# A change to a kernel

A Trainium2 kernel in raw Bass. Each change is traced through the code before it is run; then its result is given, and at the end why.

## The inputs

From the reference program:

~~~python
D_MODEL = 1024
BATCH = 1
SEQ = 2048
DEPTH = 2
GRID_W = 64
CTX_LEN = 256
HEAD_DIM = 64
N_Q_HEADS = 12
N_KV_HEADS = 4
Q_PER_KV = N_Q_HEADS // N_KV_HEADS
ATTN_W = N_Q_HEADS * HEAD_DIM
KV_W = N_KV_HEADS * HEAD_DIM
ROPE_THETA = 10000.0
ROPE_PAIRS = HEAD_DIM // 4
Q_BLOCK = 128
N_FGROUPS = 4
FGROUP_W = 64
FNET_W = N_FGROUPS * FGROUP_W
EVEN_MIX_W = ATTN_W + FNET_W
EVEN_IN_W = 2 * ATTN_W + 2 * KV_W + 2 * FNET_W
EVEN_SPLITS = [ATTN_W, 2 * ATTN_W, 2 * ATTN_W + KV_W, 2 * ATTN_W + 2 * KV_W, 2 * ATTN_W + 2 * KV_W + FNET_W]
MLSTM_HEADS = 4
MLSTM_HEAD_DIM = 256
MLSTM_W = MLSTM_HEADS * MLSTM_HEAD_DIM
CHUNK = 128
N_GATES = 4 * MLSTM_HEADS
ODD_IN_W = 5 * MLSTM_W + N_GATES
ODD_SPLITS = [MLSTM_W, 2 * MLSTM_W, 3 * MLSTM_W, 4 * MLSTM_W, 5 * MLSTM_W]
N_EVEN = (DEPTH + 1) // 2
N_ODD = DEPTH // 2
ALPHA = (2.0 * DEPTH) ** 0.25
BETA = (8.0 * DEPTH) ** -0.25
EPS = 1e-6
kernel_name = 'hybrid_gqa_fnet_mlstm_prefix_dit'
_drawn_inputs = setup_inputs
def setup_inputs(seed: int = 0) -> dict:
    key = jax.random.key(seed)
    ks = jax.random.split(key, 17)
    nrm = lambda k, shape, std: jax.random.normal(k, shape, jnp.float32) * std
    lin = jnp.linspace(3.0, 6.0, MLSTM_HEADS, dtype=jnp.float32)
    zer = jnp.zeros((MLSTM_HEADS,), jnp.float32)
    gate_base = jnp.concatenate([zer, lin, zer, lin])
    return {
        'x': nrm(ks[0], (BATCH, SEQ, D_MODEL), 1.0),
        'c': nrm(ks[1], (BATCH, D_MODEL), 1.0),
        'ctx': nrm(ks[2], (BATCH, CTX_LEN, D_MODEL), 1.0),
        'c_ctx': nrm(ks[3], (D_MODEL,), 1.0),
        'ada_w': nrm(ks[4], (DEPTH, D_MODEL, 3 * D_MODEL), 0.5 * D_MODEL ** -0.5),
        'ada_b': nrm(ks[5], (DEPTH, 3 * D_MODEL), 0.02),
        'post_ln_gain': 1.0 + nrm(ks[6], (DEPTH, D_MODEL), 0.02),
        'post_ln_bias': nrm(ks[7], (DEPTH, D_MODEL), 0.02),
        'even_w_in': nrm(ks[8], (N_EVEN, D_MODEL, EVEN_IN_W), D_MODEL ** -0.5),
        'even_q_gain': 1.0 + nrm(ks[9], (N_EVEN, HEAD_DIM), 0.02),
        'even_k_gain': 1.0 + nrm(ks[10], (N_EVEN, HEAD_DIM), 0.02),
        'even_f_gain': 1.0 + nrm(ks[11], (N_EVEN, N_FGROUPS, FGROUP_W), 0.02),
        'even_w_fmix': nrm(ks[12], (N_EVEN, N_FGROUPS, FGROUP_W, FGROUP_W), FGROUP_W ** -0.5),
        'even_w_out': nrm(ks[13], (N_EVEN, EVEN_MIX_W, D_MODEL), BETA * EVEN_MIX_W ** -0.5),
        'odd_w_in': nrm(ks[14], (N_ODD, D_MODEL, ODD_IN_W), D_MODEL ** -0.5),
        'odd_gate_bias': gate_base + nrm(ks[15], (N_ODD, N_GATES), 0.1),
        'odd_w_out': nrm(ks[16], (N_ODD, MLSTM_W, D_MODEL), BETA * MLSTM_W ** -0.5),
    }
def setup_inputs(seed=0):
    import zlib
    import numpy as np
    out = dict(_drawn_inputs(seed))
    spreads = {}
    factors = {'even_q_gain': 8.0, 'even_k_gain': 8.0, 'even_f_gain': 21.807}
    for name, (base, spread) in spreads.items():
        noise = np.random.default_rng([zlib.crc32(name.encode()), seed]).standard_normal(out[name].shape)
        drawn = base * np.exp(spread * noise) if base else spread * noise
        out[name] = __import__('jax').numpy.asarray(drawn.astype(out[name].dtype))
    for name, factor in factors.items():
        out[name] = (out[name] * factor).astype(out[name].dtype)
    return out
~~~

## The kernel

This version passes the check below. Parts that the changes do not touch are left out, as marked.

~~~python
from contextlib import ExitStack
import numpy as np
import concourse.bass as bass
from concourse import mybir
F32 = mybir.dt.float32
F32R = mybir.dt.float32r
ALU = mybir.AluOpType
ACT = mybir.ActivationFunctionType
AX = mybir.AxisListType
P = 128
D = 1024
KD = D // P
SEQ, CTX = 2048, 256
T = SEQ + CTX
NT = T // P
CT = CTX // P
LT = SEQ // P
GRID_W = 64
HD = 64
NQ, NKV = 12, 4
QPK = NQ // NKV
QW, KVW, FW = NQ * HD, NKV * HD, 256
MH, MD = 4, 256
W0_COLS = 2560
W1_COLS = 5 * D
CH = 512
# ... lines 27 to 33 left out
    def __init__(self, nc):
        self.nc, self.stack, self.all, self.sems = nc, ExitStack(), ExitStack(), []
    def sb(self, name, shape, dt=F32):
        return self.stack.enter_context(self.nc.sbuf_tensor(name, shape, dt))
    def ps(self, name, shape=(P, 512)):
        return self.stack.enter_context(self.nc.psum_tensor(name, list(shape), F32))
    def sem(self, name, count=None):
        new = [self.nc.alloc_semaphore(name if count is None else f"{name}{i}") for i in range(count or 1)]
        self.sems += new
        return new[0] if count is None else new
# ... lines 44 to 55 left out
    def __init__(self, eng, sem, base=0):
        self.eng, self.sem, self.base, self.n = eng, sem, base, 0
    def did(self, ins):
        ins.then_inc(self.sem, 1)
        self.n += 1
    def wait(self):
        self.eng.wait_ge(self.sem, self.base + self.n)
class Modulation:
    def __init__(self, nc, m, tag, a, s, chunks, nbuf, nacc):
        self.nc, self.a, self.s, self.chunks, self.nbuf, self.nacc = nc, a, s, chunks, nbuf, nacc
        self.pieces = [(l, c, h) for l, c in chunks for h in range(2)]
        self.turns = [c < 4 for l, c in chunks]
        self.sil, self.sel = m.sb(tag + "sil", [P, KD, 32]), m.sb(tag + "sel", [P, 34])
        self.wbuf, self.bias = m.sb(tag + "w", [P, nbuf, KD // 2, CH]), m.sb(tag + "bias", [1, 2, CH])
        self.rows, self.grow = m.sb(tag + "rows", [P, CH]), m.sb(tag + "grow", [2, CH])
        self.acc = [m.ps(tag + f"acc{i}") for i in range(nacc)]
        self.pcol, self.prow = m.ps(tag + "pcol"), m.ps(tag + "prow")
        self.ld, self.b_ld, self.const = m.sem(tag + "ld", nbuf), m.sem(tag + "b_ld", 2), m.sem(tag + "const")
        self.mm, self.out, self.col_mm, self.row_mm = (m.sem(tag + x) for x in ("mm", "acc_out", "col_mm", "row_mm"))
        self.row_out, self.stored, self.done = m.sem(tag + "row_out"), m.sem(tag + "stored"), m.sem(tag + "done")
    def load(self, eng, i):
        l, c, h = self.pieces[i]
        if i >= self.nbuf:
            eng.wait_ge(self.mm, i - self.nbuf + 1)
        src = self.a["ada_w"][l, h * 512:(h + 1) * 512, c * CH:(c + 1) * CH]
        eng.dma_start(self.wbuf[:, i % self.nbuf], src.rearrange("(k p) n -> p k n", p=P)).then_inc(self.ld[i % self.nbuf], 16)
        if h == 0:
            n = i // 2
            if n >= 2:
                eng.wait_ge(self.mm, 2 * n - 2)
            eng.dma_start(self.bias[:, n % 2, :], self.a["ada_b"][l:l + 1, c * CH:(c + 1) * CH]).then_inc(self.b_ld[n % 2], 16)
# ... lines 87 to 176 left out
def split_mm(nc, out, s_hi, s_lo, m_hi, m_lo, start, stop):
    nc.tensor.matmul(out, s_hi, m_hi, start=start, stop=False)
    nc.tensor.matmul(out, s_hi, m_lo, start=False, stop=False)
    return nc.tensor.matmul(out, s_lo, m_hi, start=False, stop=stop)
def projections(nc, m, a, s, keep, layer):
    L0 = layer == 0
# ... lines 183 to 191 left out
    K, RING, NST, NACC, PIECES, NX = len(steps), 2, 3, 3, 2, 3
    by_act = [c == 0 or (L0 and c >= GATED) for c, _ in steps]
    KP = KD // PIECES
    mod = keep["mod"]
    hall = m.sb(tag + "hall", [P, KD, NT, P])
    h_hi, h_lo = m.sb(tag + "h_hi", [P, RING, KD, P], F32R), m.sb(tag + "h_lo", [P, RING, KD, P], F32R)
    wst = m.sb(tag + "wst", [P, KP, CH])
    whi, wlo = m.sb(tag + "whi", [P, 2, KD, CH], F32R), m.sb(tag + "wlo", [P, 2, KD, CH], F32R)
    stage = m.sb(tag + "stage", [P, NST, NAR if L0 else CH])
    x = m.sb(tag + "x", [P, NX, D])
    stats, mv, rstd = m.sb(tag + "stats", [P, 2, 2, 6]), m.sb(tag + "mv", [P, 2, 2]), m.sb(tag + "rstd", [P, 2, 1])
    half, eps, warm = m.sb(tag + "half", [P, 1]), m.sb(tag + "eps", [P, 1]), m.sb(tag + "warm", [P, 1])
    tp = [m.ps(tag + f"tp{i}", (P, 2, 512)) for i in range(2)]
# ... lines 205 to 218 stand in the diff
    hi_done, lo_done, mm_done = m.sem(tag + "hi"), m.sem(tag + "lo"), m.sem(tag + "mm")
    out_done, out_act, stored, warm_done = m.sem(tag + "out"), m.sem(tag + "out_act"), m.sem(tag + "stored", NST), m.sem(tag + "warm_d")
    w1_ld, w1_hi, w1_lo = m.sem(tag + "w1_ld"), m.sem(tag + "w1_hi"), m.sem(tag + "w1_lo")
    w1_st = hall[:, 0:KP, NT - 4:, :].rearrange("p k t n -> p k (t n)")
    def evicted(eng, k):
        if by_act[k]:
            eng.wait_ge(out_act, sum(by_act[:k + 1]))
        else:
            eng.wait_ge(out_done, k + 1 - sum(by_act[:k + 1]))
    def staged_out(eng, n):
# ... lines 229 to 236 stand in the diff
        @block.sync
        def _(sp):
            def load_x(n):
# ... lines 240 to 244 left out
            for k, (c, t) in enumerate(steps):
# ... lines 246 to 249 left out
                if not L0 and c == 0:
                    sp.wait_ge(g_out, t + 1)
                    sp.dma_start(s["graw"][:, t * P:(t + 1) * P], gst[:, t % 2, :]).then_inc(g_stored[t % 2], 16)
# ... lines 253 to 261 left out
        def _(act):
            def load_w(j):
                c, i = divmod(j, PIECES)
                src = w_src[i * KP * P:(i + 1) * KP * P, c * CH:(c + 1) * CH].rearrange("(k p) n -> p k n", p=P)
# ... lines 266 to 271 left out
            def split_w(j):
# ... lines 273 to 281 left out
                nc.scalar.activation(whi[:, c % 2, part, :], wst[:], ACT.Copy).then_inc(w_hi, 1)
            def modulate(n):
                staged_out(act, n)
                act.wait_ge(tr_done, n + 1)
                for k in range(KD // 2, KD):
                    ins = nc.scalar.activation(hall[:, k, n, :], tp[n % 2][:, k // 4, (k % 4) * P:(k % 4 + 1) * P],
                                               ACT.Identity, bias=mod[:, layer, 0, n, k:k + 1], scale=mod[:, layer, 1, n, k:k + 1])
                ins.then_inc(hf_act, 1)
            def high(k):
                c, t = steps[k]
                act.wait_ge(hf_dve, t + 1)
# ... lines 293 to 316 stand in the diff
                if k + 1 < K:
                    high(k + 1)
                if c == 0 and t + 2 < NT:
                    modulate(t + 2)
                if by_act[k]:
                    act.wait_ge(mm_done, k + 1)
                    if k >= NST:
                        act.wait_ge(stored[k % NST], 16 * (k // NST))
# ... lines 325 to 330 stand in the diff
                elif c >= GATED:
                    act.wait_ge(mm_done, k + 1)
# ... lines 333 to 341 left out
        def _(pool):
            nc.gpsimd.memset(half[:], -0.5).then_inc(ready, 1)
            nc.gpsimd.memset(eps[:], EPS).then_inc(ready, 1)
            pool.wait_ge(ready, 2)
            def inverse_deviation(n):
                pool.wait_ge(var_done, n + 1)
                nc.gpsimd.tensor_tensor(rstd[:, n % 2, :], mv[:, n % 2, 1:2], eps[:], ALU.add).then_inc(ready, 1)
                pool.wait_ge(ready, n + 3)
                nc.gpsimd.tensor_tensor(rstd[:, n % 2, :], rstd[:, n % 2, :], half[:], ALU.pow).then_inc(rstd_done, 1)
            def low_w(j):
                c, i = divmod(j, PIECES)
                part = slice(i * KP, (i + 1) * KP)
                pool.wait_ge(w_ld, 16 * max(j, 1))
                pool.wait_ge(w_hi, max(j, 1))
                nc.gpsimd.tensor_tensor(wlo[:, c % 2, part, :], wst[:], whi[:, c % 2, part, :].bitcast(F32), ALU.subtract).then_inc(w_lo, 1)
# ... lines 357 to 366 stand in the diff
                    low_w(2)
            for j in range(3, PIECES * NCH):
# ... lines 369 to 439 left out
        def _(pe):
            def turned(n):
# ... lines 442 to 450 left out
            for k, (c, t) in enumerate(steps):
# ... lines 452 to 457 left out
                for i in range(KD):
                    if k == first_of[c] and i % KP == 0:
                        piece_low(pe, PIECES * c + i // KP)
                    mm = split_mm(nc, acc[k % NACC][:], h_hi[:, r, i, :], h_lo[:, r, i, :], whi[:, c % 2, i, :], wlo[:, c % 2, i, :], i == 0, i == KD - 1)
# ... lines 462 to 472 stand in the diff
    if not (isinstance(n, int) and n <= 0):
        eng.wait_ge(sem, base + n)
def over_turns(eng, count, before, body, after=None):
# ... lines 476 to 485 left out
def tile(fn, count, n, p, v, step):
    q = (p + step) % 2
    w = v + (p + step - q) // 2
# ... lines 489 to 495 stand in the diff
    rope = m.sb("hd_rope", [P, NR_RAW, 2, 32])
    table = m.sb("hd_table", [P, 2, 2, 4, 32])
    sq = m.sb("hd_sq", [P, NS, HD])
    ss, rs = m.sb("hd_ss", [P, 2, NS]), m.sb("hd_rs", [P, 2, NS])
    eps, half = m.sb("hd_eps", [P, NS]), m.sb("hd_half", [P, NS])
# ... lines 501 to 503 left out
    un = m.sb("hd_un", [P, 2, FW])
    g4, gf = m.sb("hd_g4", [P, 4, 32]), m.sb("hd_gf", [P, FW])
    qhi, qlo = m.sb("hd_qhi", [P, 2, 2, NPAIR // 2, P], F32R), m.sb("hd_qlo", [P, 2, 2, NPAIR // 2, P], F32R)
    rows = m.sb("hd_rows", [P, T // 2], F32R)
    tq = [m.ps(f"hd_tq{i}", (P, 2, 512)) for i in range(2)]
    tk = m.ps("hd_tk")
    gain_ld, fgain_ld, ld, v_ld = m.sem("hd_gain_ld"), m.sem("hd_fgain_ld"), m.sem("hd_ld", NR_RAW), m.sem("hd_v_ld")
    fixed_done, g_done, gf_done, table_done = (m.sem("hd_" + x) for x in ("fixed", "g", "gf", "table_done"))
# ... lines 512 to 515 left out
    stored, un_stored = m.sem("hd_stored", 2), m.sem("hd_un_stored", 2)
    mod = Modulation(nc, m, "hm_", a, s, [(0, 4), (0, 5)] + [(1, c) for c in range(6)], 2, 1)
    PIECES = len(mod.pieces)
    three = lambda t: t[:, :, 0:NPAIR // 2 * P].rearrange("p b (i n) -> p b i n", n=P)
    four = lambda t: t[:].rearrange("p (h n) -> p h n", n=P)
    with nc.Block() as block:
        @block.sync
        def _(sp):
            def load(n):
                sp.dma_start(raw[:, n % NR_RAW, :], s["proj0"][n * P:(n + 1) * P, 0:C_GATE]).then_inc(ld[n % NR_RAW], 16)
                sp.dma_start(rope[:, n % NR_RAW], a["rope"][n * P:(n + 1) * P]).then_inc(ld[n % NR_RAW], 16)
            def store(n):
# ... lines 528 to 530 left out
                for e in range(2):
                    for w, part in enumerate((qhi, qlo)):
                        sp.dma_start(pairs[e, w, :, :, n * P:(n + 1) * P],
                                     part[e * HD:(e + 1) * HD, n % 2].rearrange("p b i n -> p (b i) n").bitcast(F32)).then_inc(stored[n % 2], 16)
# ... lines 535 to 540 stand in the diff
            for n in range(NT):
                if n + 1 < PIECES:
                    mod.load(sp, n + 1)
                if n:
                    store(n - 1)
                if n + NR_RAW < NT:
                    sp.wait_ge(sq_done, n + 1)
                    sp.wait_ge(px_done, 2 * n + 2)
                    sp.wait_ge(un_done, NU * (n + 1))
# ... lines 550 to 724 left out
def attention(nc, m, a, s, keep, kres, vres, tag, q0, nq, nb, nk):
    W = nq * P
    NP, NB = nk // 2, QPK * nb
    LAT = NP > 1
    TOTAL = NKV * NB
    RING, QB = 6, 2 if LAT else TOTAL
# ... lines 731 to 733 left out
    NS = len(spans)
    NX = nq * NS
# ... lines 736 to 760 left out
    stored = m.sem(tag + "stored", 2)
# ... lines 762 to 767 left out
        V = NB // 2
# ... lines 769 to 781 left out
    with nc.Block() as block:
# ... lines 783 to 789 left out
            def load(n, p):
                h = n // nb
                cols = bass.ds((q0 + (n % nb) * nq) * P, W)
                sp.dma_start(qa[:, p, :].bitcast(F32), s["q"][bass.ds(h, 1), :, cols].rearrange("h p n -> p (h n)")).then_inc(q_ld[p], 16)
                sp.dma_start(qb[0:HD, p, :].bitcast(F32), s["q"][bass.ds(h, 1), 0:HD, cols].rearrange("h p n -> p (h n)")).then_inc(q_ld[p], 16)
# ... lines 795 to 895 left out
            def add(n, p, i):
                dve.wait_ge(e_done, n * NP + IN_DVE[i + 1] + 1)
                if i == 0:
                    if not (fixed(n) and n == 0):
                        dve.wait_ge(comb_done, n)
                    V.tensor_tensor(acc_d[:], e[:, pair(p, 0)], e[:, pair(p, 1)], ALU.add).then_inc(add_d, 1)
                else:
                    dve.wait_ge(add_d, n * 2 + i)
                    V.tensor_tensor(acc_d[:], acc_d[:], e[:, pair(p, IN_DVE[i + 1])], ALU.add).then_inc(add_d, 1)
# ... lines 905 to 945 left out
        def _(pe):
# ... lines 947 to 1025 left out
            if LAT:
                for j in range(NP - C, NP):
                    values(NKV - 1, n, 1, j)
                folded(n, 1)
            else:
                values(NKV - 1, n, n, 0)
# ... lines 1032 to 1168 stand in the diff
    t0 = 0 if L0 else CT
    N = NT - t0
    whi, wlo = out_weights.whi, out_weights.wlo
    x_src = a["x"] if L0 else s["x1"]
# ... lines 1173 to 1182 left out
    stats, mv, rstd, half = m.sb(tag + "stats", [P, 2, 6]), m.sb(tag + "mv", [P, 2]), m.sb(tag + "rstd", [P, 1]), m.sb(tag + "half", [P, 1])
# ... lines 1184 to 1187 left out
    mm_done, chain, var_done, rstd_done = m.sem(tag + "mm"), m.sem(tag + "chain"), m.sem(tag + "var"), m.sem(tag + "rstd_d")
    nrm_done, fin_done, stored, ready, h_sum = m.sem(tag + "nrm"), m.sem(tag + "fin"), m.sem(tag + "stored", 2), m.sem(tag + "ready"), m.sem(tag + "hsum")
    acc_out = m.sem(tag + "acc_out")
    first = lambda n: isinstance(n, int) and n == 0
    with nc.Block() as block:
# ... lines 1193 to 1223 left out
            def high_part(n, p, v):
                act.wait_ge(tr_done, n + 1)
                if not (isinstance(n, int) and n < 2):
                    act.wait_ge(mm_done, n - 1)
                nc.scalar.activation(y_hi[:, p], tp[p][:].rearrange("p a (k n) -> p (a k) n", n=P), ACT.Copy).then_inc(hi_done, 1)
# ... lines 1229 to 1263 left out
        def _(dve):
            K = 3
# ... lines 1266 to 1313 left out
        def _(pe):
            def products(n, p):
# ... lines 1316 to 1318 left out
                for h in range(2):
                    for k in range(KD):
                        mm = split_mm(nc, acc[p][:, h, :], y_hi[:, p, k, :], y_lo[:, p, k, :], whi[:, k, h * CH:(h + 1) * CH], wlo[:, k, h * CH:(h + 1) * CH], k == 0, k == KD - 1)
                mm.then_inc(mm_done, 1)
            def turned(n, p, v):
# ... lines 1324 to 1332 left out
            over_turns(pe, N, lambda: turned(0, 0, 0), body)
    m.end()
def gate_rows(nc, m, a, s, keep, cols, dec):
# ... lines 1336 to 1341 stand in the diff
    tp = [m.ps(f"gr_tp{i}") for i in range(2)]
    ld, ready, v_done, soft = m.sem("gr_ld"), m.sem("gr_ready"), m.sem("gr_v"), m.sem("gr_soft", 2)
    sums_done, small_ld, small_done, cols_ld = m.sem("gr_sums"), m.sem("gr_small_ld"), m.sem("gr_small"), m.sem("gr_cols_ld")
# ... lines 1345 to 1347 left out
    DIR = (slice(0, MH), slice(32, 32 + MH))
    FW_, BW_ = slice(0, 32), slice(32, R)
    end = (slice(P - 1, P), slice(0, 1))
    with nc.Block() as block:
# ... lines 1352 to 1359 stand in the diff
                sp.dma_start(tot[DIR[d], :], cum[d][:, end[d]]).then_inc(small_ld, 16)
                sp.dma_start(amax[DIR[d], :], cmax[d][:, end[d]]).then_inc(small_ld, 16)
# ... lines 1362 to 1366 left out
            for d in range(2):
                sp.dma_start(s["dec"][d * MH:(d + 1) * MH, :], decr[DIR[d], :]).then_inc(dec_stored, 16)
            sp.wait_ge(dec_stored, 32)
            sp.dma_start(dec[:], s["dec"].rearrange("r c -> (r c)").unsqueeze(0).broadcast_to([P, 2 * MH * NT])).then_inc(dec_ld, 16)
            for d in range(2):
                sp.wait_ge(big_done, d + 1)
                sp.dma_start(s["mrow"][d * MH:(d + 1) * MH, :].rearrange("h (c n) -> (h c) n", n=P), big[d][:]).then_inc(m_stored, 16)
            sp.wait_ge(m_stored, 32)
            sp.wait_ge(dec_ld, 16)
        @block.gpsimd
# ... lines 1377 to 1386 stand in the diff
                nc.scalar.activation(tmp[d][:], tmp[d][:], ACT.Exp, scale=-1.0).then_inc(soft[d], 1)
            for d in range(2):
# ... lines 1389 to 1393 left out
            for d in range(2):
                for t, sc in ((wgt[d], 1.0), (itr[d], 1.0), (low[d], -1.0)):
                    n += 1
                    act.wait_ge(arg_done, n)
                    nc.scalar.activation(t[:], t[:], ACT.Exp, scale=sc).then_inc(exp_done, 1)
        @block.vector
        def _(dve):
            c = Steps(dve, v_done)
            V = nc.vector
# ... lines 1403 to 1416 stand in the diff
                V.tensor_copy(itr[d][:, 0:1], cum[d][:, end[d]]).then_inc(sums_done, 1)
            dve.wait_ge(small_ld, 64)
            dve.wait_ge(ready, 9)
            for dst, src in ((tot_t, tot), (amax_t, amax)):
# ... lines 1421 to 1430 left out
            V.tensor_tensor(decr[:], m_in[:], m_last[:], ALU.subtract).then_inc(small_done, 1)
# ... lines 1432 to 1439 left out
            for d in range(2):
                dve.wait_ge(tr_done, d + 1)
                src = tp[d][:, 0:NQT * HC].rearrange("p (q r) -> p q r", q=NQT)
# ... lines 1443 to 1453 left out
def mlstm(nc, m, a, s, keep, cols, dec, out_weights):
    VC, RING, NVW = MD + 2, 3, 3
# ... lines 1456 to 1472 left out
    ld = [[m.sem(f"ml_ld{d}{p}") for p in range(2)] for d in range(2)]
# ... lines 1474 to 1477 left out
    stored = [m.sem(f"ml_stored{i}") for i in range(RING)]
# ... lines 1479 to 1482 left out
    NC, NU = len(ctx_units), len(units)
    fresh = [v < TURNS // 2 for v, *_ in units]
    before = [sum(fresh[:u]) for u in range(NU + 1)]
# ... lines 1486 to 1494 left out
            def load(d, p, c, latent):
                rows = slice(c * P, (c + 1) * P)
                sp.dma_start(kb[:, d, p, :], s["proj1"][rows, C1_K:C1_K + D]).then_inc(ld[d][p], 16)
                if latent:
                    sp.dma_start(qb[:, d, p, :], s["proj1"][rows, C1_Q:C1_Q + D]).then_inc(ld[d][p], 16)
                    sp.dma_start(bound[:, d, p], s["mrow"][d * MH:(d + 1) * MH, rows].unsqueeze(0).broadcast_to([P, MH, P])).then_inc(ld[d][p], 16)
                sp.dma_start(vb[:, d, p, :, 0:MD], s["proj1"][rows, C1_V:C1_V + D].rearrange("p (h n) -> p h n", n=MD)).then_inc(ld[d][p], 16)
# ... lines 1502 to 1690 left out
def laid_out(x, c, ctx, c_ctx, ada_w, ada_b, post_ln_gain, post_ln_bias, even_w_in, even_q_gain, even_k_gain,
# ... lines 1692 to 1703 left out
    mix = np.zeros((2, P, P), even_w_fmix.dtype)
    for g in range(4):
        o = (g % 2) * HD
        mix[g // 2, o:o + HD, o:o + HD] = even_w_fmix[0, g]
    a["fmix"] = mix
    a["w_out0"], a["w_out1"] = even_w_out[0], odd_w_out[0]
# ... lines 1710 to 1718 stand in the diff
    return {n: np.ascontiguousarray(np.asarray(v)) for n, v in a.items()}
def tables():
    t = {"ident": np.eye(P)}
    t["mod_sel"] = np.concatenate([np.tile(np.eye(32)[:, 0:2], (4, 1)), np.eye(P)[:, 0:1] * (np.arange(32) < 2)], 1)
# ... lines 1723 to 1731 left out
    for name, length in (("dft_lat", SEQ), ("dft_ctx", CTX)):
        R = length // P
        p, r, mm = np.arange(P)[:, None, None], np.arange(R)[None, :, None], np.arange(P)[None, None, :]
# ... lines 1735 to 1742 left out
def program(nc, a, out):
# ... lines 1744 to 1769 left out
    attention(nc, m, a, s, keep, kres, vres, "ac_", 0, CT, 1, CT)
    m.end()
# ... lines 1772 to 1785 stand in the diff
    gate_rows(nc, m, a, s, keep, cols, dec)
    m.end()
    mlstm(nc, m, a, s, keep, cols, dec, out_weights)
# ... lines 1789 to 1804 left out
~~~

## The check

Each version is built for the chip and then run in the instruction-level simulator with its race detector on. The run must end, and the outputs must be finite and agree with the reference within bounds. A version can fail by a data race, a semaphore race, a deadlock, NaN or inf, wrong values, a read of memory that it has not written, or a refusal by the build. The simulator fills memory that was never written with NaN and refuses most reads of bytes that still belong to an earlier tile. The race detector takes semaphore waits and drains, with what follows from them, as order. Queue order serves between TensorE's matmuls and transposes, except in the row-tile case below; on another engine it does not order a compute instruction's write after an earlier compute instruction's read, whatever the distance. It also counts as data races, when nothing orders them, two engines on one PSUM bank and 32-partition quadrant, reads included; two matmuls from different row tiles of one tiling mode into one bank and quadrant; and two Pool instructions in which different Q7 cores both read or both write the same 16 partitions, the cores being counted from each operand's start partition. A wait on an engine's compute instruction covers its earlier compute instructions. Most reads of SBUF or PSUM bytes last written under another tensor's name are refused, padding included.

## Change 1, to the kernel above

~~~diff
--- before.py
+++ after.py
@@ -205,14 +205,12 @@
     acc = [m.ps(tag + f"acc{i}") for i in range(NACC)]
     if not L0:
         sg = m.sb(tag + "sg", [P, CH])
-        wg_hi, wg_lo = m.sb(tag + "wg_hi", [P, KD, P], F32R), m.sb(tag + "wg_lo", [P, KD, P], F32R)
+        wg = m.sb(tag + "wg", [P, KD, 32])
         gst, gbias = m.sb(tag + "gst", [P, 2, P]), m.sb(tag + "gbias", [P, 1])
         gacc = m.ps(tag + "gacc")
-        g_ld, g_hi, g_lo = m.sem(tag + "g_ld"), m.sem(tag + "g_hi"), m.sem(tag + "g_lo")
+        g_ld = m.sem(tag + "g_ld")
         g_mm, g_out, g_stored = m.sem(tag + "g_mm"), m.sem(tag + "g_out"), m.sem(tag + "g_stored", 2)
         sg_done, sgz_done = m.sem(tag + "sg_done"), m.sem(tag + "sgz_done")
-        wg_st = hall[:, KP:KP + 2, NT - 4:, :]
-        by_tile = lambda w: w[:].rearrange("p (a b) n -> p a b n", a=2)
     x_ld, stats_done, var_done, rstd_done, xn_done = m.sem(tag + "x_ld", NX), m.sem(tag + "stats_d"), m.sem(tag + "var"), m.sem(tag + "rstd_d"), m.sem(tag + "xn")
     ready, tr_done, hf_dve, hf_act = m.sem(tag + "ready"), m.sem(tag + "tr"), m.sem(tag + "hf_dve"), m.sem(tag + "hf_act")
     w_ld, w_hi, w_lo = m.sem(tag + "w_ld"), m.sem(tag + "w_hi"), m.sem(tag + "w_lo")
@@ -229,8 +227,6 @@
         if n == NT - 4:
             eng.wait_ge(w1_lo, 1)
             eng.wait_ge(w1_hi, 1)
-            if not L0:
-                eng.wait_ge(g_lo, 1)
     def piece_low(eng, j):
         eng.wait_ge(w1_lo, 1) if j == 1 else eng.wait_ge(w_lo, j if j else 1)
     with nc.Block() as block:
@@ -293,24 +289,18 @@
                 act.wait_ge(hf_act, t + 1)
                 if k >= RING:
                     act.wait_ge(mm_done, k - RING + 1)
-                    if not L0 and k - RING < NT:
-                        act.wait_ge(g_mm, k - RING + 1)
                 nc.scalar.activation(h_hi[:, k % RING], hall[:, :, t, :], ACT.Copy).then_inc(hi_done, 1)
             act.wait_ge(ready, 2)
             nc.scalar.activation(warm[:], half[:], ACT.Identity).then_inc(warm_done, 1)
             load_w(0)
             load_w(1)
             if not L0:
-                for i in range(2):
-                    act.dma_start(wg_st[:, i], a["w_gate"][i * KP * P:(i + 1) * KP * P].rearrange("(k p) n -> p k n", p=P)).then_inc(g_ld, 16)
+                act.dma_start(wg[:], a["w_gate"].rearrange("(k p) n -> p k n", p=P)).then_inc(g_ld, 16)
                 act.dma_start(gbias[:], a["gate_bias"]).then_inc(g_ld, 16)
             split_w(0)
             modulate(0)
             high(0)
             split_w(1)
-            if not L0:
-                act.wait_ge(g_ld, 48)
-                nc.scalar.activation(by_tile(wg_hi), wg_st, ACT.Copy).then_inc(g_hi, 1)
             modulate(1)
             for k, (c, t) in enumerate(steps):
                 i = k - first_of[c]
@@ -325,6 +315,7 @@
                     nc.scalar.activation(stage[:, k % NST, :], acc[k % NACC][:], ACT.Silu if c else ACT.Copy).then_inc(out_act, 1)
                     if not L0:
                         act.wait_ge(g_mm, t + 1)
+                        act.wait_ge(g_ld, 32)
                         if t >= 2:
                             act.wait_ge(g_stored[t % 2], 16 * (t // 2))
                         nc.scalar.activation(gst[:, t % 2, :], gacc[:, 0:P], ACT.Identity, bias=gbias[:]).then_inc(g_out, 1)
@@ -357,10 +348,6 @@
             inverse_deviation(0)
             inverse_deviation(1)
             low_w(0)
-            if not L0:
-                pool.wait_ge(g_ld, 48)
-                pool.wait_ge(g_hi, 1)
-                nc.gpsimd.tensor_tensor(by_tile(wg_lo), wg_st, by_tile(wg_hi).bitcast(F32), ALU.subtract).then_inc(g_lo, 1)
             for n in range(2, NT):
                 inverse_deviation(n)
                 if n == 8:
@@ -462,11 +449,15 @@
                 mm.then_inc(mm_done, 1)
                 if not L0 and c == 0:
                     if t == 0:
-                        pe.wait_ge(g_lo, 1)
+                        pe.wait_ge(g_ld, 32)
                     else:
                         pe.wait_ge(g_out, t)
-                    for i in range(KD):
-                        mm = split_mm(nc, gacc[:, 0:P], wg_hi[:, i, :], wg_lo[:, i, :], h_hi[:, r, i, :], h_lo[:, r, i, :], i == 0, i == KD - 1)
+                    pe.wait_ge(hf_dve, t + 1)
+                    pe.wait_ge(hf_act, t + 1)
+                    for half in range(2):
+                        for g in range(4):
+                            i = 4 * half + g
+                            mm = nc.tensor.matmul(gacc[32 * g:32 * g + 32, 0:P], wg[:, i, :], hall[:, i, t, :], start=(half == 0), stop=(half == 1))
                     mm.then_inc(g_mm, 1)
     m.end()
 def wait(eng, sem, base, n):
@@ -489,7 +480,7 @@
     if not isinstance(n, int) or 0 <= n + step < count:
         fn(n + step, q, w)
 def heads(nc, m, a, s, keep, kres, vres):
-    NHD, NU, NR_RAW = NQ + NKV, FW // HD, 3
+    NHD, NU, NR_RAW = NQ + NKV, FW // HD, 4
     NS, ND, NPAIR = NHD + NU, NQ + 2 * NKV, NQ // 2
     SPLIT = ((0, NQ), (NQ, NHD))
     raw = m.sb("hd_raw", [P, NR_RAW, C_GATE])
@@ -535,6 +526,7 @@
             load(0)
             load(1)
             load(2)
+            load(3)
             sp.dma_start(mod.sel[:], a["mod_sel"]).then_inc(mod.const, 16)
             sp.dma_start(mod.sil[:], s["sil"]).then_inc(mod.const, 16)
             mod.load(sp, 0)
@@ -1032,137 +1024,215 @@
                 folded(n - 1, n - 1)
                 folded(n, n)
 class OutWeights:
-    def __init__(self, nc, m, layer, w):
+    def __init__(self, nc, m, layer, w, depth):
         tag = f"ow{layer}_"
-        self.nc, self.w, self.tag = nc, w, tag
+        self.nc, self.w, self.tag, self.depth = nc, w, tag, depth
         self.whi, self.wlo = m.sb(tag + "whi", [P, KD, D], F32R), m.sb(tag + "wlo", [P, KD, D], F32R)
-        self.wst = m.sb(tag + "wst", [P, D])
+        self.wst = m.sb(tag + "wst", [P, depth, D])
     def signals(self, m):
-        self.ld, self.hi, self.lo = (m.sem(self.tag + x) for x in ("ld", "hi", "lo"))
+        self.ld, self.hi, self.lo = m.sem(self.tag + "ld", self.depth), m.sem(self.tag + "hi"), m.sem(self.tag + "lo")
     def load(self, eng, k):
-        eng.wait_ge(self.lo, k)
-        eng.dma_start(self.wst[:], self.w[bass.ds(k * P, P), :]).then_inc(self.ld, 16)
+        if k >= self.depth:
+            eng.wait_ge(self.lo, k - self.depth + 1)
+        eng.dma_start(self.wst[:, k % self.depth], self.w[k * P:(k + 1) * P, :]).then_inc(self.ld[k % self.depth], 16)
     def high_part(self, act, k):
-        act.wait_ge(self.ld, k * 16 + 16)
-        self.nc.scalar.activation(self.whi[:, k, :], self.wst[:], ACT.Copy).then_inc(self.hi, 1)
+        act.wait_ge(self.ld[k % self.depth], k // self.depth * 16 + 16)
+        self.nc.scalar.activation(self.whi[:, k, :], self.wst[:, k % self.depth], ACT.Copy).then_inc(self.hi, 1)
     def low_part(self, pool, k):
         pool.wait_ge(self.hi, k + 1)
-        self.nc.gpsimd.tensor_tensor(self.wlo[:, k, :], self.wst[:], self.whi[:, k, :].bitcast(F32), ALU.subtract).then_inc(self.lo, 1)
+        self.nc.gpsimd.tensor_tensor(self.wlo[:, k, :], self.wst[:, k % self.depth], self.whi[:, k, :].bitcast(F32), ALU.subtract).then_inc(self.lo, 1)
 def fourier(nc, m, a, s, keep, out_weights):
     jobs = ((0, CT, "dft_ctx"), (CT, LT, "dft_lat"))
-    H = LT // 2
+    H, Q = LT // 2, LT // 4
     u = m.sb("fo_u", [P, NT, FW])
     ev, od = m.sb("fo_ev", [P, H - 1, FW]), m.sb("fo_od", [P, H - 1, FW])
+    ep, em, op, om = (m.sb("fo_" + x, [P, Q - 1, FW]) for x in ("ep", "em", "op", "om"))
+    side = m.sb("fo_side", [P, 14, FW])
     z = m.sb("fo_z", [P, H + 1 + 2, 3, FW])
     tabs = [m.sb("fo_" + name, [P, 2, R, P]) for _, R, name in jobs]
     head_tab, mix = m.sb("fo_head", [P, 2, P]), m.sb("fo_mix", [P, 2, P])
-    g12 = m.sb("fo_g", [P, 2, 2, P])
-    yt = m.sb("fo_yt", [P, 2, 4, P])
-    o = m.sb("fo_o", [P, 2, FW])
+    g = m.sb("fo_g", [P, 3, 2, P])
+    yt, back = m.sb("fo_yt", [P, 2, 4, P]), m.sb("fo_back", [P, 2, 4, P])
+    NO = 6
+    o = m.sb("fo_o", [P, NO, FW])
     pg, py, po = m.ps("fo_pg"), [m.ps(f"fo_py{i}") for i in range(2)], [m.ps(f"fo_po{i}") for i in range(2)]
-    ld, chain, z_done = m.sem("fo_ld"), m.sem("fo_chain"), m.sem("fo_z_done")
+    small_ld, u_ld, tab_ld = m.sem("fo_small_ld"), m.sem("fo_u_ld"), m.sem("fo_tab_ld")
+    chain, ctx_done, even_done, odd_done = (m.sem("fo_" + x) for x in ("chain", "ctx", "even", "odd"))
     g_mm, g_done = m.sem("fo_g_mm"), m.sem("fo_g_done")
-    y_mm, y_out, o_mm, o_out, stored = m.sem("fo_y_mm"), m.sem("fo_y_out"), m.sem("fo_o_mm"), m.sem("fo_o_out"), m.sem("fo_stored", 2)
+    y_mm, y_out, back_out, o_mm, o_out, stored = m.sem("fo_y_mm"), m.sem("fo_y_out"), m.sem("fo_back_out"), m.sem("fo_o_mm"), m.sem("fo_o_out"), m.sem("fo_stored", NO)
     out_weights.signals(m)
-    outs = [(j, R, r, (H + 1 + r if j == 0 else min(r, R - r)), j == 1 and r > H) for j, (_, R, _) in enumerate(jobs) for r in range(R)]
+    sums = [(0, 0, H + 1), (0, 1, H + 2)] + [(1, r, r) for r in (0, 8, 4, 2, 6, 1, 3, 5, 7)]
+    turned = [j == 1 and 0 < r < H for j, r, _ in sums]
+    outs = [(y, False) for y in range(2)] + [(y, flip) for y in range(2, len(sums)) for flip in ((False, True) if turned[y] else (False,))]
+    first_out = [next(n for n, (v, _) in enumerate(outs) if v == y) for y in range(len(sums))]
+    ends = [max(n for n, (v, _) in enumerate(outs) if v == y) for y in range(len(sums))]
+    assert len(outs) == NT
     with nc.Block() as block:
         @block.sync
         def _(sp):
-            sp.dma_start(head_tab[:], a["dft_head"].rearrange("c p n -> p c n")).then_inc(ld, 16)
-            sp.dma_start(mix[:], a["fmix"].rearrange("c p n -> p c n")).then_inc(ld, 16)
-            sp.dma_start(u[:], s["un"].rearrange("(t p) n -> p t n", p=P)).then_inc(ld, 16)
-            for tab, (_, _, name) in zip(tabs, jobs):
-                sp.dma_start(tab[:], a[name]).then_inc(ld, 16)
-            for k in range(KD):
+            sp.dma_start(u[:, CT:CT + H], s["un"][CTX:CTX + H * P].rearrange("(t p) n -> p t n", p=P)).then_inc(u_ld, 16)
+            sp.dma_start(head_tab[:], a["dft_head"].rearrange("c p n -> p c n")).then_inc(small_ld, 16)
+            sp.dma_start(mix[:], a["fmix"].rearrange("c p n -> p c n")).then_inc(small_ld, 16)
+            sp.dma_start(tabs[0][:], a["dft_ctx"]).then_inc(small_ld, 16)
+            sp.wait_ge(u_ld, 48)
+            sp.dma_start(tabs[1][:], a["dft_lat"]).then_inc(tab_ld, 16)
+            for k in range(2):
                 out_weights.load(sp, k)
-            for n, (j, R, r, _, _) in enumerate(outs):
+            for n, (y, flip) in enumerate(outs):
+                j, r, _ = sums[y]
+                R = jobs[j][1]
                 sp.wait_ge(o_out, n + 1)
                 rows = s["four"][0:CTX] if j == 0 else s["four"][CTX:T]
-                sp.dma_start(rows.rearrange("(m r) c -> r m c", r=R)[r], o[:, n % 2, :]).then_inc(stored[n % 2], 16)
-            for i in range(2):
-                sp.wait_ge(stored[i], 16 * (len(outs) // 2))
+                sp.dma_start(rows.rearrange("(m r) c -> r m c", r=R)[R - r if flip else r], o[:, n % NO, :]).then_inc(stored[n % NO], 16)
+                if n % 2 and 2 + n // 2 < KD:
+                    out_weights.load(sp, 2 + n // 2)
+            for i in range(NO):
+                sp.wait_ge(stored[i], 16 * (len(outs) // NO))
         @block.gpsimd
         def _(pool):
             for k in range(KD):
                 out_weights.low_part(pool, k)
         @block.vector
         def _(dve):
-            dve.wait_ge(ld, 80)
+            V = nc.vector
             c = Steps(dve, chain)
-            c.did(nc.vector.tensor_tensor(z[:, H + 1, 0, :], u[:, 0], u[:, 1], ALU.add))
-            c.did(nc.vector.tensor_tensor(z[:, H + 2, 0, :], u[:, 0], u[:, 1], ALU.subtract))
+            C1, C2, C3 = (float(np.cos(np.pi * i / 8)) for i in (1, 2, 3))
+            def add(out, x, y, op=ALU.add):
+                c.did(V.tensor_tensor(out, x, y, op))
+            def fused(out, x, k, y, op=ALU.add):
+                c.did(V.scalar_tensor_tensor(out, x, float(k), y, ALU.mult, op))
+            re, im = (lambda r: z[:, r, 0, :]), (lambda r: z[:, r, 1, :])
+            s0, d0, bp, bm, t, t2, bb, gp, gm, h1, h3, w, b, d = (side[:, i] for i in range(14))
+            dve.wait_ge(u_ld, 48)
+            add(re(H + 1), u[:, 0], u[:, 1])
+            V.tensor_tensor(re(H + 2), u[:, 0], u[:, 1], ALU.subtract).then_inc(ctx_done, 1)
             x = u[:, CT:]
-            c.did(nc.vector.tensor_tensor(ev[:], x[:, 1:H], x[:, LT - 1:H:-1], ALU.add))
-            c.did(nc.vector.tensor_tensor(od[:], x[:, 1:H], x[:, LT - 1:H:-1], ALU.subtract))
-            for r in range(H + 1):
-                c.did(nc.vector.tensor_tensor(z[:, r, 0, :], x[:, 0], x[:, H], ALU.add if r % 2 == 0 else ALU.subtract))
-            c.did(nc.vector.memset(z[:, 0:H + 1:H, 1:3, :], 0.0))
-            for i in range(1, H):
-                c.wait()
-                for r in range(H + 1):
-                    co = float(np.cos(2 * np.pi * ((i * r) % LT) / LT))
-                    c.did(nc.vector.scalar_tensor_tensor(z[:, r, 0, :], ev[:, i - 1], co, z[:, r, 0, :], ALU.mult, ALU.add))
-                for r in range(1, H):
-                    si = -float(np.sin(2 * np.pi * ((i * r) % LT) / LT))
-                    if i == 1:
-                        c.did(nc.vector.tensor_scalar(z[:, r, 1, :], od[:, 0], si, None, ALU.mult))
-                    else:
-                        c.did(nc.vector.scalar_tensor_tensor(z[:, r, 1, :], od[:, i - 1], si, z[:, r, 1, :], ALU.mult, ALU.add))
+            add(ev[:], x[:, 1:H], x[:, LT - 1:H:-1])
+            add(s0, x[:, 0], x[:, H])
+            add(d0, x[:, 0], x[:, H], ALU.subtract)
+            add(od[:], x[:, 1:H], x[:, LT - 1:H:-1], ALU.subtract)
             c.wait()
-            nc.vector.tensor_scalar(z[:, 1:H, 2, :], z[:, 1:H, 1, :], -1.0, None, ALU.mult).then_inc(z_done, 1)
+            add(ep[:], ev[:, 0:Q - 1], ev[:, H - 2:Q - 1:-1])
+            add(em[:], ev[:, 0:Q - 1], ev[:, H - 2:Q - 1:-1], ALU.subtract)
+            add(bp, s0, ev[:, Q - 1])
+            add(bm, s0, ev[:, Q - 1], ALU.subtract)
+            add(op[:], od[:, 0:Q - 1], od[:, H - 2:Q - 1:-1])
+            add(om[:], od[:, 0:Q - 1], od[:, H - 2:Q - 1:-1], ALU.subtract)
+            c.wait()
+            add(t2, ep[:, 0], ep[:, 2])
+            add(bb, bp, ep[:, 1])
+            add(t, ep[:, 0], ep[:, 2], ALU.subtract)
+            add(re(4), bp, ep[:, 1], ALU.subtract)
+            fused(gp, em[:, 1], C2, d0)
+            fused(gm, em[:, 1], -C2, d0)
+            c.did(V.tensor_scalar(h1, em[:, 2], C3, None, ALU.mult))
+            c.did(V.tensor_scalar(h3, em[:, 2], -C1, None, ALU.mult))
+            add(w, om[:, 0], om[:, 2])
+            add(im(4), om[:, 2], om[:, 0], ALU.subtract)
+            fused(b, op[:, 1], C2, od[:, Q - 1])
+            fused(d, op[:, 1], C2, od[:, Q - 1], ALU.subtract)
+            c.wait()
+            add(re(0), bb, t2)
+            add(re(8), bb, t2, ALU.subtract)
+            fused(re(2), t, C2, bm)
+            fused(re(6), t, -C2, bm)
+            fused(h1, em[:, 0], C1, h1)
+            fused(h3, em[:, 0], C3, h3)
+            fused(im(2), w, -C2, om[:, 1], ALU.subtract)
+            fused(im(6), w, -C2, om[:, 1])
+            c.did(V.tensor_scalar(s0, op[:, 2], C1, None, ALU.mult))
+            c.did(V.tensor_scalar(d0, op[:, 2], -C3, None, ALU.mult))
+            c.wait()
+            V.tensor_scalar(z[:, 2:H:2, 2, :], z[:, 2:H:2, 1, :], -1.0, None, ALU.mult).then_inc(even_done, 1)
+            add(re(1), gp, h1)
+            add(re(7), gp, h1, ALU.subtract)
+            add(re(3), gm, h3)
+            add(re(5), gm, h3, ALU.subtract)
+            fused(bp, op[:, 0], C3, s0)
+            fused(bm, op[:, 0], C1, d0)
+            c.wait()
+            fused(im(1), bp, -1.0, b, ALU.subtract)
+            add(im(7), b, bp, ALU.subtract)
+            fused(im(3), bm, -1.0, d, ALU.subtract)
+            add(im(5), d, bm, ALU.subtract)
+            c.wait()
+            V.tensor_scalar(z[:, 1:H:2, 2, :], z[:, 1:H:2, 1, :], -1.0, None, ALU.mult).then_inc(odd_done, 1)
             for n in range(len(outs)):
                 dve.wait_ge(o_mm, n + 1)
-                if n >= 2:
-                    dve.wait_ge(stored[n % 2], 16 * (n // 2))
-                nc.vector.tensor_copy(o[:, n % 2, :], po[n % 2][:, 0:FW]).then_inc(o_out, 1)
+                if n >= NO:
+                    dve.wait_ge(stored[n % NO], 16 * (n // NO))
+                V.tensor_copy(o[:, n % NO, :], po[n % 2][:, 0:FW]).then_inc(o_out, 1)
         @block.scalar
         def _(act):
-            for k in range(KD):
+            act.dma_start(u[:, 0:CT], s["un"][0:CTX].rearrange("(t p) n -> p t n", p=P)).then_inc(u_ld, 16)
+            act.dma_start(u[:, CT + H:], s["un"][CTX + H * P:].rearrange("(t p) n -> p t n", p=P)).then_inc(u_ld, 16)
+            act.wait_ge(g_mm, 1)
+            src = pg[:].rearrange("p (c h n) -> p c h n", c=2, h=2)
+            nc.scalar.activation(g[:, 0:2], src, ACT.Copy).then_inc(g_done, 1)
+            nc.scalar.activation(g[:, 2], src[:, 1], ACT.Copy, scale=-1.0).then_inc(g_done, 1)
+            k = 0
+            for y in range(len(sums)):
+                act.wait_ge(y_mm, y + 1)
+                if y >= 2:
+                    act.wait_ge(o_mm, ends[y - 2] + 1)
+                src = py[y % 2][:].rearrange("p (c n) -> p c n", c=4)
+                nc.scalar.activation(yt[:, y % 2], src, ACT.Copy).then_inc(y_out, 1)
+                if turned[y]:
+                    nc.scalar.activation(back[:, y % 2], src[:, :, ::-1], ACT.Copy).then_inc(back_out, 1)
+                if y >= 4 and k < KD:
+                    out_weights.high_part(act, k)
+                    k += 1
+            while k < KD:
                 out_weights.high_part(act, k)
-            act.wait_ge(g_mm, 1)
-            nc.scalar.activation(g12[:], pg[:].rearrange("p (c h n) -> p c h n", c=2, h=2), ACT.Copy).then_inc(g_done, 1)
-            for n in range(len(outs)):
-                act.wait_ge(y_mm, n + 1)
-                if n >= 2:
-                    act.wait_ge(o_mm, n - 1)
-                nc.scalar.activation(yt[:, n % 2], py[n % 2][:].rearrange("p (c n) -> p c n", c=4), ACT.Copy).then_inc(y_out, 1)
+                k += 1
         @block.tensor
         def _(pe):
-            pe.wait_ge(ld, 80)
+            pe.wait_ge(small_ld, 48)
             for c in range(2):
                 for h in range(2):
                     mm = nc.tensor.matmul(pg[:, (2 * c + h) * P:(2 * c + h + 1) * P], head_tab[:, c, :], mix[:, h, :], start=True, stop=True)
             mm.then_inc(g_mm, 1)
-            pe.wait_ge(z_done, 1)
+            pe.wait_ge(ctx_done, 1)
             def mixed(n):
-                pe.wait_ge(y_out, n + 1)
+                y, flip = outs[n]
+                if flip:
+                    pe.wait_ge(back_out, sum(turned[:y + 1]))
+                else:
+                    pe.wait_ge(y_out, y + 1)
                 if n == 0:
-                    pe.wait_ge(g_done, 1)
+                    pe.wait_ge(g_done, 2)
                 if n >= 2:
                     pe.wait_ge(o_out, n - 1)
+                src = back if flip else yt
                 for h in range(2):
                     for c in range(2):
-                        mm = nc.tensor.matmul(po[n % 2][:, h * P:(h + 1) * P], yt[:, n % 2, 2 * h + c, :], g12[:, c, h, :], start=(c == 0), stop=(c == 1))
+                        mm = nc.tensor.matmul(po[n % 2][:, h * P:(h + 1) * P], src[:, y % 2, 2 * h + c, :], g[:, 2 if flip and c else c, h, :], start=(c == 0), stop=(c == 1))
                 mm.then_inc(o_mm, 1)
-            for n, (j, R, r, slot, conj) in enumerate(outs):
-                if n >= 2:
-                    pe.wait_ge(y_out, n - 1)
+            for y, (j, r, slot) in enumerate(sums):
+                if y == 2:
+                    pe.wait_ge(tab_ld, 16)
+                    pe.wait_ge(even_done, 1)
+                if y == 7:
+                    pe.wait_ge(odd_done, 1)
+                if y >= 2:
+                    pe.wait_ge(y_out, y - 1)
+                    pe.wait_ge(back_out, sum(turned[:y - 1]))
                 co, si = tabs[j][:, 0, r, :], tabs[j][:, 1, r, :]
                 re, im, nim = (z[:, slot, i, :] for i in range(3))
-                if conj:
-                    im, nim = nim, im
                 for h in range(2):
                     cols = slice(h * P, (h + 1) * P)
                     for c, terms in enumerate((((re, co), (im, si)), ((re, si), (nim, co)))):
-                        if j == 0:
+                        if j == 0 or r in (0, H):
                             terms = terms[:1]
-                        dst = py[n % 2][:, (2 * h + c) * P:(2 * h + c + 1) * P]
+                        dst = py[y % 2][:, (2 * h + c) * P:(2 * h + c + 1) * P]
                         for i, (lhs, rhs) in enumerate(terms):
                             mm = nc.tensor.matmul(dst, lhs[:, cols], rhs, start=(i == 0), stop=(i == len(terms) - 1))
                 mm.then_inc(y_mm, 1)
-                if n:
-                    mixed(n - 1)
-            mixed(len(outs) - 1)
+                if y:
+                    for n in range(first_out[y - 1], ends[y - 1] + 1):
+                        mixed(n)
+            for n in range(first_out[-1], ends[-1] + 1):
+                mixed(n)
 def mixer_out(nc, m, a, s, keep, layer, out, out_weights):
     L0 = layer == 0
     tag = f"mo{layer}_"
@@ -1336,6 +1406,8 @@
     HC, R, NQT = MH * NT, 36, 4
     grid = lambda n, w=P: [m.sb(f"gr_{n}{d}", [HC, w]) for d in range(2)]
     li, lf, tmp, cum, av, cmax, big, wgt, itr, low = (grid(n) for n in ("li", "lf", "tmp", "cum", "av", "cmax", "big", "wgt", "itr", "low"))
+    parts = [m.sb(f"gr_parts{d}", [HC, 2, 4, P]) for d in range(2)]
+    f_sum, i_sum = m.sem("gr_f_sum", 2), m.sem("gr_i_sum", 2)
     m_in_c, m_last_c = grid("m_in_c", 1), grid("m_last_c", 1)
     small = lambda n: m.sb("gr_" + n, [R, NT])
     tot, amax, tot_t, amax_t, m_t, m_in_t, m_in, m_last, decr = (small(n) for n in ("tot", "amax", "tot_t", "amax_t", "m_t", "m_in_t", "m_in", "m_last", "decr"))
@@ -1352,8 +1424,9 @@
         @block.sync
         def _(sp):
             for d in range(2):
-                for dst, row in ((lf[d], 64 + 32 * d), (li[d], 32 * d)):
-                    sp.dma_start(dst[:], s["graw"][row:row + MH, :].rearrange("h (c n) -> (h c) n", n=P)).then_inc(ld, 16)
+                for kind, row in enumerate((8 + 4 * d, 4 * d)):
+                    for g in range(4):
+                        sp.dma_start(parts[d][:, kind, g, :], s["graw"][32 * g + row:32 * g + row + MH, :].rearrange("h (c n) -> (h c) n", n=P)).then_inc(ld, 16)
             sp.wait_ge(ready, 9)
             for d in range(2):
                 sp.wait_ge(sums_done, d + 1)
@@ -1377,10 +1450,15 @@
         def _(pool):
             for t in (tot, amax, tot_t, amax_t, m_t, m_in_t, m_in, m_last, decr):
                 nc.gpsimd.memset(t[:], 0.0).then_inc(ready, 1)
+            pool.wait_ge(ld, 256)
+            for d in range(2):
+                nc.gpsimd.tensor_tensor(parts[d][:, 1, 0:2, :], parts[d][:, 1, 0:2, :], parts[d][:, 1, 2:4, :], ALU.add).then_inc(i_sum[d], 1)
+                pool.wait_ge(i_sum[d], 1)
+                nc.gpsimd.tensor_tensor(li[d][:], parts[d][:, 1, 0, :], parts[d][:, 1, 1, :], ALU.add).then_inc(i_sum[d], 1)
         @block.scalar
         def _(act):
-            act.wait_ge(ld, 64)
             for d in range(2):
+                act.wait_ge(f_sum[d], 2)
                 nc.scalar.activation(tmp[d][:], lf[d][:], ACT.Abs).then_inc(soft[d], 1)
             for d in range(2):
                 act.wait_ge(soft[d], 1)
@@ -1403,14 +1481,20 @@
             def do(ins):
                 c.did(ins)
                 c.wait()
-            dve.wait_ge(ld, 64)
+            dve.wait_ge(ld, 256)
             for d in range(2):
+                V.tensor_tensor(parts[d][:, 0, 0:2, :], parts[d][:, 0, 0:2, :], parts[d][:, 0, 2:4, :], ALU.add).then_inc(f_sum[d], 1)
+                dve.wait_ge(f_sum[d], 1)
+                V.tensor_tensor(lf[d][:], parts[d][:, 0, 0, :], parts[d][:, 0, 1, :], ALU.add).then_inc(f_sum[d], 1)
+            for d in range(2):
+                dve.wait_ge(f_sum[d], 2)
                 step = 1 if d == 0 else -1
                 do(V.tensor_scalar(big[d][:], lf[d][:], 0.0, None, ALU.min))
                 dve.wait_ge(soft[d], 3)
                 do(V.tensor_tensor(big[d][:], big[d][:], tmp[d][:], ALU.subtract))
                 do(V.memset(low[d][:], 1.0))
                 do(V.tensor_tensor_scan(cum[d][:, ::step], low[d][:, ::step], big[d][:, ::step], 0.0, ALU.mult, ALU.add))
+                dve.wait_ge(i_sum[d], 2)
                 do(V.tensor_tensor(av[d][:], li[d][:], cum[d][:], ALU.subtract))
                 do(V.memset(wgt[d][:], 0.0))
                 do(V.tensor_tensor_scan(cmax[d][:, ::step], wgt[d][:, ::step], av[d][:, ::step], -MASKED, ALU.add, ALU.max))
@@ -1710,9 +1794,9 @@
     w = odd_w_in[0]
     oz = w[:, 3 * D:5 * D].reshape(D, 2, 4, CH // 2).transpose(0, 2, 1, 3).reshape(D, 2 * D)
     a["w1"] = np.concatenate([w[:, D:3 * D], w[:, 0:D], oz], 1)
-    wg = np.zeros((D, P), w.dtype)
+    wg = np.zeros((D, 32), w.dtype)
     gb = np.zeros((P, 1), odd_gate_bias.dtype)
-    for kind, row in ((0, 0), (1, 64), (2, 32), (3, 96)):
+    for kind, row in ((0, 0), (1, 8), (2, 4), (3, 12)):
         wg[:, row:row + MH] = w[:, 5 * D + kind * MH:5 * D + (kind + 1) * MH]
         gb[row:row + MH, 0] = odd_gate_bias[0, kind * MH:(kind + 1) * MH]
     a["w_gate"], a["gate_bias"] = wg, gb
@@ -1772,14 +1856,14 @@
     attention(nc, m, a, s, keep, kres, vres, "al_", CT, 4, LT // 4, NT)
     m.end()
     attention_stack.close()
-    out_weights = OutWeights(nc, m, 0, a["w_out0"])
+    out_weights = OutWeights(nc, m, 0, a["w_out0"], 2)
     weights_stack, m.stack = m.stack, ExitStack()
     fourier(nc, m, a, s, keep, out_weights)
     m.end()
     mixer_out(nc, m, a, s, keep, 0, s["x1"], out_weights)
     weights_stack.close()
     projections(nc, m, a, s, keep, 1)
-    out_weights = OutWeights(nc, m, 1, a["w_out1"])
+    out_weights = OutWeights(nc, m, 1, a["w_out1"], 1)
     weights_stack, m.stack = m.stack, ExitStack()
     cols, dec = m.sb("cols", [P, 2, 4, MH, NT]), m.sb("dec", [P, 2 * MH * NT])
     scan_stack, m.stack = m.stack, ExitStack()
~~~

### Trace

1. The diff, hunk by hunk.
- projections: `wg_hi`, `wg_lo`, `wg_st`, `g_hi`, `g_lo` go; `wg` [P, KD, 32] comes, loaded on `g_ld`. `high` loses its `g_mm` wait, and Pool and ACT lose the gate split.
- PE: eight fp32 matmuls into `gacc[32g:32g+32]` read `hall`.
- heads: `NR_RAW` 3 to 4, plus `load(3)`.
- OutWeights: `wst` gets `depth` slots and `ld` one semaphore per slot.
- fourier: rewritten as a folded 16-point transform, reversed copies in `back`, six `o` slots.
- gate_rows: `parts`, `f_sum`, `i_sum`; 16 loads. laid_out: gate columns 0, 4, 8, 12. program: depths 2 and 1.

2. Gate products. Who writes `wg` first? One DMA; `gbias` is the second, so `g_ld` ends at 32, which PE awaits at t=0. `hall[:, i, t]` is written by DVE and ACT: `pe.wait_ge(hf_dve, t + 1)` and `hf_act` cover both halves, and printed code writes each tile once, after staging. Output starts at 0, 32, 64, 96, legal column tiles; K is 128, so row tiles do not differ. Does `start=(half == 0)` of g=1 wipe g=0? The Trainium skill's PSUM page makes the zero region bank by written quadrant, so the four groups are independent. All 128 rows are written before ACT reads `gacc[:, 0:P]` behind `g_mm`. At t=1 PE waits `g_out` 1, at t=17 it waits 17.

3. Removed waits. The old `g_mm` wait protected `h_hi` and `h_lo` from the gate matmuls, which no longer read them; `mm_done` k-1 remains for ACT. `g_lo` in `staged_out` protected `wg_st` inside `hall`, now gone. Lines 369 to 439 are unprinted; a surviving `g_mm` wait there still gets its 18 increments.

4. Gate layout. Kinds 0, 1, 2, 3 sit at columns 0, 8, 4, 12. gate_rows reads lf from `8 + 4 * d` (kinds 1, 3) and li from `4 * d` (kinds 0, 2), adding four groups. Is the bias counted four times? `gb` fills rows 0 to 15 only, so once.
The 2·2·4 = 16 loads give `ld` 256, as awaited. DVE adds kind 0 and Pool kind 1, in disjoint bytes; each second add waits for 1 from the first, and only the second takes the count to 2. `act.wait_ge(f_sum[d], 2)` and DVE's `i_sum[d]` 2 precede the printed reads. Every Pool operand starts at partition 0, so core assignment agrees.

5. heads. `load(3)` fills slot 3; the refill guard uses `n + NR_RAW < NT`. Consumers and the load call fall in left-out lines. Growth is one `C_GATE` row plus 256 bytes; the total cannot be formed.

6. OutWeights. Slot k%2 is reloaded after `lo` reaches k-1, meaning piece k-2 was subtracted, itself after its `hi`. `k // depth * 16 + 16` matches per slot. With depth 1 `m.sem(name, 1)` returns a list, so indexing works. The load no longer uses `bass.ds`; would a runtime k in mlstm break `if k >= self.depth`? The calls there are left out; the printed mlstm code uses Python slices and unit lists, consistent with integers.

7. fourier arithmetic. H=8, Q=4. `ev[:, H-2:Q-1:-1]` is 6, 5, 4, pairing i=1,2,3 with 7,6,5. Even r: r=4 gives bp−ep2, r=2 gives bm+C2·t, r=6 bm−C2·t. Odd r: r=1 is gp+h1 with h1 = C1·em1+C3·em3; r=3 is gm+h3 with h3 = C3·em1−C1·em3; 7 and 5 mirror. Imaginary: r=2 is −C2·w−om2; r=1 is −(C3·op1+C1·op3)−(C2·op2+od4); r=3 is −(C1·op1−C3·op3)−(C2·op2−od4); r=5 and 7 change the right sign. Bin 2048−(16m+r) is row 127−m of residue 16−r, conjugated: `src[:, :, ::-1]` and the negated `g[:, 2]` give that.

8. Same-engine hazards. `s0` and `d0` are rewritten in the fourth group; their last reads were in groups two and three, each closed by `c.wait()`. `bp` and `bm` are rewritten in the fifth, last read in three and four. `h1` and `h3` are updated a group after creation. No pair inside one group depends on another. Slots 0 and 8 have no imaginary part written; `r in (0, H)` trims the terms to re, so no NaN is read. `even_done` covers y=2..6, `odd_done` y=7..10; `ctx_done` covers the earlier add of slot 9.

9. Output ring. Outs number 2+2+14 = 18, three per `o` slot; final `stored` is 48. At n=6 DVE waits 16, at n=17 32. `py` for y=4 waits `y_out` 3 and the `back_out` count through y=2; for y=6, `back_out` is 1, from y=4. `yt` and `back` at y wait for `o_mm` through `ends[y-2]`. `po` waits `o_out` n-1. `pg` is read after `g_mm`, and `g_done` 2 covers both writes. The reversed PSUM read on ACT is a negative element step at a 4-byte dtype; the Trainium skill states no bar to it, though it does not measure that form.

10. Deadlock in SP's interleaved loads? `load(k)` comes after store n=2k−3 and waits `lo` k−1, hence high_part(k−2) at y=k+2. For k=4: n=5, y=6 needs `y_mm` 7 and `o_mm` 6; PE issues sums 6 after outs 4 and 5, and DVE is not stopped before n=12. For k=2, y=4 needs `o_mm` 3 while SP holds at n=1; DVE can reach n=7. For k=7: n=11, y=9, `o_mm` 12. Each request but that for k=2 looks backward, and for k=2 DVE can run ahead, so no cycle forms.

11. Space in fourier. u 18432, ev and od 14336, four folds 12288, side 14336, z 33792, tables 18432, head and mix 2048, g 3072, yt and back 8192, o 6144: 131072. Weights 65536+8192 = 73728. Sum 204800, 200 KiB, against about 208 KiB usable in the Trainium skill's SBUF page. Residents in `keep` include `mod`, at least about 2304 bytes by its indices; the rest is left out. About 8 KiB of room remains for them, so a refusal is possible but not shown.

12. Weighing. No printed line gives a certain fault. The possible ones are space in fourier and heads, then unseen call sites. The riskiest new access is PE's direct read of `hall` for the gates, closed by `pe.wait_ge(hf_dve, t + 1)` and `pe.wait_ge(hf_act, t + 1)`. The forecast is a pass.

Verdict before the run: it passes the check (chance of passing: 80 in 100).

### Result

The version passed the check. It also gave the right result on a Trainium2 chip.

## Why change 1 passed

A near version deadlocked:

~~~text
DeadlockException: Deadlock detected!
simulate(): machine quiescent with 5 timeline(s) still parked — deadlock:
  The program has branches, so an instruction said to be still to come may never run.
  Core 0: DVE is stuck at I-15976 (EventSemaphore, just before kernel.py:1164): fo_o_mm (Sem112) is 17 and must be >= 18. Everything found on this core that adds to it has run; PE I-16240 (Matmult, kernel.py:1209) is the last in program order.
[cut]
~~~

From that version to this one:

~~~diff
--- before.py
+++ after.py
@@ -1232,5 +1232,6 @@
                     for n in range(first_out[y - 1], ends[y - 1] + 1):
                         mixed(n)
-            mixed(len(outs) - 1)
+            for n in range(first_out[-1], ends[-1] + 1):
+                mixed(n)
 def mixer_out(nc, m, a, s, keep, layer, out, out_weights):
     L0 = layer == 0
~~~

The easiest place to break is the tail of PE's loop in `fourier`. Results are emitted one sum late, and a turned sum yields two outputs, so indices of `sums` and `outs` no longer coincide. There are 11 sums and 18 outputs: y=0 to 3 give one each (n=0 to 3), and y=4 to 10 give two each (n=4 to 17). Inside the loop `for n in range(first_out[y - 1], ends[y - 1] + 1)` stops, in its last pass, with the outputs of sum 9, that is at n=15. The last sum, y=10, still owes n=16 and n=17.

The passing tail, `for n in range(first_out[-1], ends[-1] + 1)`, issues both, so `o_mm` reaches 18. The near version's `mixed(len(outs) - 1)` issues only n=17, so `o_mm` ends at 17. DVE at n=16 waits for 17 and is let through by the increment meant for n=17; by the code its copy would then take what n=14 left in `po[0]`. At n=17 it waits for 18 and parks. The message agrees: `fo_o_mm` "is 17 and must be >= 18", everything found that adds to it having run.

The deciding rule comes from the code: `dve.wait_ge(o_mm, n + 1)` over `range(len(outs))` needs one `o_mm` increment per output. `assert len(outs) == NT` checks the list, not the emission.

The trace in hindsight. The outcome rests on steps 7 to 10, whose recount agrees: 18 outputs, `stored` 48, and SP's load waits forming no cycle. None of them walks PE's tail loop; step 9 counts 18 outputs without checking that 18 `mixed` calls are issued, and the last step names the `hall` read as riskiest instead. The `hall` waits do hold as quoted. The result settles the space doubts for `fourier` and `heads`, and the reversed ScalarE read of `py`, which also gave the right result on the chip. Steps 3, 5, 6 and 11 rested partly on left-out lines: the DVE code of `projections`, the consumers in `heads`, the `load` calls in `mlstm`, and the residents in `keep`.

To carry over. When a loop that emits its consumer one step late changes from one output per step to several, count the calls issued after the loop and compare the semaphore's final value with the consumer's last wait.
